# A change to a kernel

A Trainium2 kernel in raw Bass. Each change is traced through the code before it is run; then its result is given, and at the end why.

## The inputs

From the reference program:

~~~python
D_MODEL = 1024
BATCH = 1
SEQ = 512
DEPTH = 2
HEAD_DIM = 64
MLA_HEADS = 8
MLA_NOPE = 64
MLA_ROPE = 32
MLA_V = 64
MLA_Q_LORA = 384
MLA_KV_LORA = 256
ROPE_THETA = 10000.0
SWA_HEADS = 8
SWA_KV_HEADS = 2
SWA_WINDOW = 128
REL_BUCKETS = 32
REL_MAX_DIST = 128
FOX_HEADS = 16
D_FF = 4 * D_MODEL
D_PLE = 256
BLOCK_Q = 128
DN_ALPHA = (2 * DEPTH) ** 0.25
DN_BETA = (8 * DEPTH) ** -0.25
NORM_EPS = 1e-5
NEG_INF = -1e30
N_EVEN = (DEPTH + 1) // 2
N_ODD = DEPTH // 2
EVEN_SPLIT = (MLA_Q_LORA, MLA_KV_LORA, MLA_ROPE, SWA_HEADS * HEAD_DIM,
              SWA_KV_HEADS * HEAD_DIM, SWA_KV_HEADS * HEAD_DIM)
EVEN_IN = MLA_Q_LORA + MLA_KV_LORA + MLA_ROPE + (SWA_HEADS + 2 * SWA_KV_HEADS) * HEAD_DIM
EVEN_MIX = MLA_HEADS * MLA_V + SWA_HEADS * HEAD_DIM
ODD_SPLIT = (FOX_HEADS * HEAD_DIM, FOX_HEADS * HEAD_DIM, FOX_HEADS * HEAD_DIM, FOX_HEADS)
ODD_IN = 3 * FOX_HEADS * HEAD_DIM + FOX_HEADS
ODD_MIX = FOX_HEADS * HEAD_DIM
DEPTH_2 = 1
GLA_HEADS = 4
GLA_DK = 64
def setup_inputs(seed=0):
    out = dict(first_inputs(seed))
    for name, value in second_inputs(seed + 1).items():
        if name != "x":
            out[name + "_2"] = value
    return out
def setup_inputs(seed=0):
    import zlib
    import numpy as np
    out = dict(_drawn_inputs(seed))
    spreads = {}
    factors = {'ev_q_norm': 8.0,
     'ev_kv_norm': 8.0,
     'ev_sinks': 32.602,
     'ple_b_gate': 7.487,
     'b_gate_2': 8.0,
     'gla_norm_g_2': 7.882,
     'norm2_g_2': 4.797,
     'norm_f_g_2': 22.575,
     'rel_bias': 3.003}
    for name, (base, spread) in spreads.items():
        noise = np.random.default_rng([zlib.crc32(name.encode()), seed]).standard_normal(out[name].shape)
        drawn = base * np.exp(spread * noise) if base else spread * noise
        out[name] = __import__('jax').numpy.asarray(drawn.astype(out[name].dtype))
    for name, factor in factors.items():
        out[name] = (out[name] * factor).astype(out[name].dtype)
    return out
~~~

## The kernel

This version passes the check below. Parts that the changes do not touch are left out, as marked.

~~~python
from contextlib import ExitStack
import numpy as np
import concourse.bass as bass
from concourse import mybir
F32 = mybir.dt.float32
F32R = mybir.dt.float32r
ALU = mybir.AluOpType
ACT = mybir.ActivationFunctionType
P = 128
S = 512
T = S // P
D = 1024
KD = D // P
# ... lines 14 to 21 left out
HD = 64
MLA_H, SWA_H, FOX_H = 8, 8, 16
ROPE = 32
MLA_SCALE = (HD + ROPE) ** -0.5
# ... lines 26 to 30 left out
GLA_H, DK, DV, GCH = 4, 64, 128, 64
# ... lines 32 to 34 left out
STAGES = [("cq", 4), ("ckv", 4), ("qs", 4), ("kn", 1), ("uq", 3), ("vm", 1), ("out0", 8),
          ("up0", 32), ("down0", 32), ("ple0", 10),
          ("fox", 24), ("out1", 8), ("up1", 32), ("down1", 32), ("ple1", 10),
# ... lines 38 to 43 left out
WINDOW_AT = [0, 128, 384, 640]
CAUSAL_S = [(0, 0), (2, 0), (0, 128), (1, 0)]
WINDOW_S = [(0, 0), (0, 128), (1, 0), (1, 256)]
CAUSAL_ORDER = [(3, 1), (0, 3), (2, 3), (1, 4)]
WINDOW_ORDER = [(0, 2), (1, 2), (2, 4), (3, 4)]
CAUSAL_T = [0, 512, 1024, 896]
WINDOW_T = [0, 256, 512, 768]
LATENTS = (3, 4, 0, 1, 2)
CONST_ALL = 16 * 10
E_FIRST = 6
E_FOX = 12
FOX0 = 16
def kind_of(h):
    return "mla" if h < MLA_H else "swa" if h < FOX0 else "fox"
def block_order(kind):
    return WINDOW_ORDER if kind == "swa" else CAUSAL_ORDER
def item_slot(h):
    return h % 2 if h < MLA_H else h // 2 % 2
def prob_slots(h):
# ... lines 63 to 73 stand in the diff
def swa_head(h):
    j = (h - MLA_H) // 2
    return j + 4 * (h % 2)
def out_tile(h):
    return h // 2 if h < FOX0 else (h - FOX0) // 2
class Order:
    def __init__(self, engine, sem):
        self.engine, self.sem, self.n, self.extra = engine, sem, 0, 0
    def __call__(self, instruction):
        self.n += 1
        instruction.then_inc(self.sem, 1)
        self.engine.wait_ge(self.sem, self.n + self.extra)
    def mark(self, instruction):
        self.n += 1
        instruction.then_inc(self.sem, 1)
    def settled(self):
        self.engine.wait_ge(self.sem, self.n + self.extra)
    def stand(self):
        self.n += 1
# ... lines 93 to 104 left out
def program(nc, d, out):
    ctx = ExitStack()
    with ctx:
        def sb(name, shape, dt=F32, at=ctx):
            return at.enter_context(nc.sbuf_tensor(name, shape, dt))
        def sem(name):
            return ctx.enter_context(nc.semaphore(name))
        X = sb("X", [P, T, D])
        XTH = sb("XTH", [P, KD, S], F32R)
        XTL = sb("XTL", [P, KD, S], F32R)
# ... lines 115 to 135 left out
        PS = ctx.enter_context(nc.psum_tensor("PS", [P, 8, S], F32))
        PSF = PS[:, :, :].rearrange("p b n -> p (b n)")
# ... lines 138 to 143 left out
        ROT = sb("ROT", [P, 4, S], at=prepare)
# ... lines 145 to 150 left out
        SWR = sb("SWR", [P, KD, RANK], at=gates)
        SWH = sb("SWH", [P, KD, P], F32R, at=gates)
        SWL = sb("SWL", [P, KD, P], F32R, at=gates)
        ZT = sb("ZT", [RANK, S], at=gates)
        BF = sb("BF", [P, RANK], at=gates)
        LZ = sb("LZ", [P, T * RANK], at=gates)
        LA = sb("LA", [P, T * RANK], at=gates)
        LF = sb("LF", [P, T * RANK], at=gates)
        gates.close()
        attend = ExitStack()
        AQH = sb("AQH", [P, 2, S], F32R, at=attend)
        AQL = sb("AQL", [P, 2, S], F32R, at=attend)
        AKH = sb("AKH", [P, 2, S], F32R, at=attend)
        AKL = sb("AKL", [P, 2, S], F32R, at=attend)
        AVH = sb("AVH", [P, 2, T, P], F32R, at=attend)
        AVL = sb("AVL", [P, 2, T, P], F32R, at=attend)
        PTH = sb("PTH", [P, 2, 1280], F32R, at=attend)
        PTL = sb("PTL", [P, 2, 1280], F32R, at=attend)
# ... lines 169 to 175 stand in the diff
        VS = sb("VS", [P, T, P], at=first)
        BIAS = sb("BIAS", [P, SWA_H, 2 * P], at=first)
        GAIN = sb("GAIN", [P, 5], at=first)
        SINK = sb("SINK", [P, SWA_H], at=first)
        NSINK = sb("NSINK", [P, SWA_H], at=first)
        CMV = sb("CMV", [P, 8, 2], at=first)
        CBN = sb("CBN", [P, 8, 6], at=first)
        CSTD = sb("CSTD", [P, 8], at=first)
        CRS = sb("CRS", [P, 8], at=first)
        first.close()
        second = ExitStack()
        QF = sb("QF", [P, KD, S], at=second)
        KF = sb("KF", [P, KD, S], at=second)
        VF = sb("VF", [P, T, D], at=second)
        PB2 = sb("PB2", [P, 4, 1280], at=second)
        BC = sb("BC", [P, 2, S], at=second)
        CC_ROWS = sb("CC_ROWS", [RANK, S], at=second)
        CTOK = sb("CTOK", [P, T, RANK], at=second)
# ... lines 194 to 202 left out
        YN = HT[:, 16:24, :].rearrange("p (t k) n -> p t (k n)", t=T)
# ... lines 204 to 241 left out
        ST = sb("ST", [P, 2, 2 * DV], at=third)
        STH = sb("STH", [P, 2, 2, 2 * DV], F32R, at=third)
        STL = sb("STL", [P, 2, 2, 2 * DV], F32R, at=third)
        GN = sb("GN", [P, DV], at=third)
        OBN = sb("OBN", [P, GLA_H, 6], at=third)
        OMV = sb("OMV", [P, GLA_H, 2], at=third)
        OSTD = sb("OSTD", [P, GLA_H], at=third)
        ORS = sb("ORS", [P, GLA_H], at=third)
        decays = ExitStack()
        GL = sb("GL", [P, T, 2 * P], at=decays)
        GA = sb("GA", [P, T, 2 * P], at=decays)
        GLH = sb("GLH", [P, T, 2 * P], F32R, at=decays)
        GLL = sb("GLL", [P, T, 2 * P], F32R, at=decays)
        decays.close()
        narrow = ExitStack()
        _gl_ga = sb("KEEP_GL_GA", [P, 2 * T, 2 * P], at=narrow)
        TWH = sb("TWH", [P, KD, P], F32R, at=narrow)
        TWL = sb("TWL", [P, KD, P], F32R, at=narrow)
        narrow.close()
# ... lines 261 to 266 stand in the diff
        hi_split = sem("hi_split")
        lo_split = sem("lo_split")
        chunk_used = sem("chunk_used")
        const_landed = sem("const_landed")
        xs_landed = [sem(f"first_input_landed{j}") for j in range(4)]
        x_landed = sem("residual_landed")
        vec_landed = sem("vec_landed")
        gate_landed = sem("gate_landed")
        bias_out = sem("bias_out")
        bias_stored = sem("bias_stored")
        bias_landed = sem("bias_landed")
        idle_made = sem("idle_made")
        consts_made = sem("consts_made")
        xt_hi = sem("xt_hi")
        xt_ready = sem("xt_ready")
        yt_copied = sem("yt_copied")
        yt_ready = sem("yt_ready")
        bias_made = sem("bias_made")
        evac = sem("evacuated")
        lat_sq = sem("latent_squares")
        lat_std = sem("latent_std")
        lat_normed = sem("latent_normed")
        lat_turned = sem("latent_turned")
# ... lines 290 to 295 stand in the diff
        staged = sem("staged")
        vstaged = sem("values_staged")
        scored = sem("scored")
        masked = sem("masked")
        sunk = sem("sinks_exp")
        biased = sem("exp_biases")
        expd = sem("exponentials")
        summed = sem("exp_sums")
        normed = sem("normalised")
        last_normed = sem("last_normalised")
        turned = sem("probs_turned")
        pt_hi = sem("probs_hi")
        pt_lo = sem("probs_lo")
        o_ready = sem("head_out")
        o_hi = sem("head_out_hi")
        o_lo = sem("head_out_lo")
        bc_landed = [sem(f"bc_landed{j}") for j in range(2)]
        gates_logit = sem("fgate_logits")
        gates_ln = sem("fgate_ln")
# ... lines 315 to 366 left out
        def _(sp):
# ... lines 368 to 375 left out
            def load_row(h):
                if h == FOX0:
                    sp.wait_ge(rows_stored, 16)
                if h >= FOX0 + 2:
                    sp.wait_ge(masked, 4 * (h - 1))
                src = d["gate_rows"][h - FOX0:h - FOX0 + 1, :].to_broadcast([P, S])
                sp.dma_start(BC[:, h % 2, :], src).then_inc(bc_landed[h % 2], 16)
            over_chunks(sp, RAW, FIRST["fox"] + 19, load)
            load_row(FOX0)
            load_row(FOX0 + 1)
            over_chunks(sp, FIRST["fox"] + 19, FIRST["out1"] + RAW, load)
            for h in range(FOX0 + 2, FOX0 + FOX_H):
# ... lines 388 to 391 left out
                sp.dma_start(out[:, t, :], X[:, t, :]).then_inc(out_stored, 16)
            sp.wait_ge(out_stored, 16 * T)
        @block.gpsimd
        def _(pool):
            own = Order(pool, pool_own)
            def cut(i, j):
                pool.wait_ge(landed[j % RAW], 16 * (j // RAW + 1) + 16 * i)
                if j >= WS:
                    pool.wait_ge(chunk_used, j - WS + 1 + RAW * i)
                pool.sem_inc(hi_split, 1)
                pool.tensor_scalar(WH[:, j % WS, :], RW[:, j % RAW, :], 1.0, 1.0,
                                   ALU.mult, ALU.mult).then_inc(hi_split, 1)
                pool.wait_ge(hi_split, 2 * (j + 1) + 2 * RAW * i)
                pool.tensor_tensor(WL[:, j % WS, :], RW[:, j % RAW, :], WH[:, j % WS, :].bitcast(F32),
                                   ALU.subtract).then_inc(lo_split, 1)
            def stage(hi, lo, src, done):
                own(pool.tensor_scalar(hi, src, 1.0, 1.0, ALU.mult, ALU.mult))
                pool.tensor_tensor(lo, src, hi.bitcast(F32), ALU.subtract).then_inc(done, 1)
# ... lines 410 to 416 stand in the diff
            def stage_queries(s, q):
                stage(AQH[:, s, :], AQL[:, s, :], q, staged)
            def stage_values(s, v):
                stage(AVH[:, s, :, :], AVL[:, s, :, :], v, vstaged)
            def normalise(h):
                kind, s = kind_of(h), h % prob_slots(h)
                pool.wait_ge(summed, h + 1)
                at = (WINDOW_AT + [896]) if kind == "swa" else (CAUSAL_AT + [1280])
                for i in range(T - 1 if kind == "mla" else T):
                    p = probs(h)[:, at[i]:at[i + 1]]
                    x = pool.tensor_scalar(p, p, SM[:, s, i:i + 1], 1.0, ALU.mult, ALU.mult)
                x.then_inc(normed, 1)
            own(pool.memset(ONE[:, :], 1.0))
            for j in range(RAW):
                cut(0, j)
            over_chunks(pool, RAW, FIRST["out0"], cut)
            pool.wait_ge(plain_out, 4)
            pool.wait_ge(first_staged, 1)
            stage_mla(1)
            cut(0, FIRST["out0"])
            pool.wait_ge(plain_out, 6)
# ... lines 438 to 441 left out
            for s in range(15):
                h = s + 3
                if h < MLA_H:
# ... lines 445 to 448 left out
                elif h % 2 == 0 and h < FOX0:
                    pool.wait_ge(scored, 28 if h == MLA_H else 4 * (h - 2))
                    if h < MLA_H + 4:
                        stage_pair(h // 2 % 2, QS[:, (h - MLA_H) // 2, :], KS[:, :])
                    else:
                        stage_queries(h // 2 % 2, QS[:, (h - MLA_H) // 2, :])
# ... lines 455 to 460 left out
            c = FIRST["fox"] + 16
            over_chunks(pool, FIRST["out0"] + WS - 1, c + 3, cut)
            pool.wait_ge(evac, E_FOX - 3)
            stage(AQH[:, 0, :], AQL[:, 0, :], QF[:, 0, :], staged)
            cut(0, c + 3)
            stage(AKH[:, 0, :], AKL[:, 0, :], KF[:, 0, :], staged)
            cut(0, c + 4)
            stage(AQH[:, 1, :], AQL[:, 1, :], QF[:, 1, :], staged)
            cut(0, c + 5)
            stage(AKH[:, 1, :], AKL[:, 1, :], KF[:, 1, :], staged)
# ... lines 471 to 475 left out
            normalise(FOX0)
            for s in range(15):
                if s % 2 == 0 and s + 4 < FOX_H:
                    n = (s + 4) // 2
                    pool.wait_ge(scored, 4 * (FOX0 + s + 2))
                    stage_pair(n % 2, QF[:, n, :], KF[:, n, :])
                if s % 2:
                    n = (s + 1) // 2
                    if n >= 2:
                        pool.wait_ge(o_ready, FOX0 + 2 * n - 2)
                    stage_values(n % 2, VF[:, :, n * P:(n + 1) * P])
                normalise(FOX0 + s + 1)
            over_chunks(pool, FIRST["out1"] + WS - 1, CHUNKS, cut)
        @block.tensor
        def _(pe):
            def mm(o, a, b, start, stop):
                return pe.matmul(o, a, b, start=start, stop=stop)
            def occupy(bank, n):
                for _ in range(n):
                    mm(PS[:, bank, :].rearrange("p (t n) -> p t n", t=T), IDLE[:, :],
                       IDLE[:, :].unsqueeze(1).to_broadcast([P, T, P]), True, True)
            def mm3(o, ah, al, bh, bl, start, stop):
                mm(o, ah, bh, start, False)
                mm(o, ah, bl, False, False)
                return mm(o, al, bh, False, stop)
# ... lines 501 to 503 left out
            def features(c, bank, r=0, new=0, freed=None, steps=None):
                columns, k_tiles = (0, P, 2 * P, 3 * P), KD
                for k in range(k_tiles):
# ... lines 507 to 511 left out
                    for m, col in enumerate(columns):
# ... lines 513 to 515 left out
                        x = mm3(PS[:, bank + m, :], WH[:, cc % WS, w], WL[:, cc % WS, w],
                                XTH[:, k, :], XTL[:, k, :], k == 0, k == k_tiles - 1)
# ... lines 518 to 522 left out
            def tokens(c, bank, h=XTH, l=XTL, k_tiles=KD, new=0, steps=None, freed=None):
                for k in range(k_tiles):
# ... lines 525 to 529 left out
                    for t in range(T):
# ... lines 531 to 534 left out
                        x = mm3(PS[:, bank + t, :], h[:, k, ts], l[:, k, ts],
# ... lines 536 to 548 left out
            def wide_tile(t, c, h, l, first, last):
                ts = slice(t * P, (t + 1) * P)
                for n in range(2):
                    w = slice(UNIT * n, UNIT * (n + 1))
                    x = mm3(PS[:, 2 * t + n, :], h[:, ts], l[:, ts],
# ... lines 554 to 566 left out
                        pe.wait_ge(hi_split, 2 * (c + 2))
                        for n in range(2):
                            w = slice(UNIT * n, UNIT * (n + 1))
                            mm(PS[:, n, :], h[:, 0:P], WH[:, (c + 1) % WS, w], False, False)
                            mm(PS[:, n, :], l[:, 0:P], WH[:, (c + 1) % WS, w], False, False)
                        chunk(c + 1)
                        for n in range(2):
                            w = slice(UNIT * n, UNIT * (n + 1))
                            x = mm(PS[:, n, :], h[:, 0:P], WL[:, (c + 1) % WS, w], False, True)
                    else:
                        x = wide_tile(t, c + 1, *b, False, True)
                    x.then_inc(*((tile_done, 1) if t < T - 1 else (chunk_used, 2)))
            def outward(c, heads):
                for k in range(KD - 2):
                    wide(c + k, 0, XTH[:, k, :], XTL[:, k, :], k == 0,
                         late=(o_lo, heads) if k == 0 else None)
                wide_end(c + KD - 2, *((XTH[:, k, :], XTL[:, k, :]) for k in (KD - 2, KD - 1)))
            def qk(h):
                kind, s = kind_of(h), item_slot(h)
# ... lines 586 to 592 stand in the diff
                rows = slice(a, a + (96 if kind == "mla" else HD))
                for step, (i, _) in enumerate(block_order(kind)):
                    k0 = max(0, i - 1) * P if kind == "swa" else 0
                    n = (i + 1) * P - k0
# ... lines 597 to 604 stand in the diff
                        for j, _ in CAUSAL_ORDER[step - 1:step + 1]:
                            bank, col = CAUSAL_S[j]
                            diagonal = slice(col + j * P, col + (j + 1) * P)
                            x = mm(PS[:, bank, diagonal], IDENT_R[:, :], TRI_R[:, :], False, True)
                            x.then_inc(scored, 1)
            def turn(h):
                window = kind_of(h) == "swa"
                pe.wait_ge(normed, h + 1)
                if h < MLA_H:
                    pe.wait_ge(last_normed, h + 1)
                if h:
                    pe.wait_ge(pt_lo, h)
                at, to = (WINDOW_AT, WINDOW_T) if window else (CAUSAL_AT, CAUSAL_T)
                for i in range(T):
                    k0 = max(0, i - 1) if window else 0
                    for kb in range(k0, i + 1):
                        o = 3 * S + to[kb] + P * (i - kb)
                        p = at[i] + P * (kb - k0)
                        x = pe.transpose(PSF[:, o:o + P], probs(h)[:, p:p + P], IDENT[:, :])
                x.then_inc(turned, 1)
            def pv(h):
# ... lines 626 to 631 left out
                if window:
                    for kb in (0, 2, 1, 3):
                        n = min(2, T - kb) * P
                        p = slice(WINDOW_T[kb], WINDOW_T[kb] + n)
                        x = mm3(PS[:, bank, kb * P:kb * P + n], AVH[:, v, kb, :], AVL[:, v, kb, :],
                                PTH[:, s, p], PTL[:, s, p], kb == 0, kb == 3)
                else:
                    for kb in range(T):
                        n = S - kb * P
                        p = slice(CAUSAL_T[kb], CAUSAL_T[kb] + n)
                        x = mm3(PS[:, bank, kb * P:S], AVH[:, v, kb, :], AVL[:, v, kb, :],
                                PTH[:, s, p], PTL[:, s, p], kb == 0, kb == 3)
                x.then_inc(o_ready, 1)
            def attend(first):
# ... lines 646 to 652 left out
                for h in range(first, last + 1):
# ... lines 654 to 657 left out
                    if h == FOX0:
# ... lines 659 to 665 left out
            def boundary(b, embed=None):
# ... lines 667 to 670 left out
                for t in range(T):
# ... lines 672 to 688 left out
                    src = YN[:, t, :] if kind == "rms" else X[:, t, :]
                    for k in range(KD):
                        x = pe.transpose(PS[:, 2 * t + k // 4, P * (k % 4):P * (k % 4 + 1)],
                                         src[:, k * P:(k + 1) * P], IDENT[:, :])
# ... lines 693 to 716 left out
            def down(c, k_tiles, groups, g0, k0):
                order = (0, 1, 2, 3) if groups % 2 == 0 else (2, 3, 0, 1)
                pe.wait_ge(relued, g0 + groups - 1)
                def one(k, r):
                    pe.wait_ge(hs_ready, k0 + k + 1 + 4 * r)
# ... lines 722 to 731 left out
                pe.wait_ge(hs_ready, k0 + k_tiles - 1)
                wide_end(c + k_tiles - 2, *((HSH[:, k, :], HSL[:, k, :]) for k in (0, 1)),
                         parts_ready=k0 + k_tiles)
            def embed_tile(c, layer, half, t):
# ... lines 736 to 742 left out
                for k in range(PLE_K):
                    w = slice(UNIT * k, UNIT * (k + 1))
                    x = mm3(PS[:, t, :], EH[:, k, ts], EL[:, k, ts],
# ... lines 746 to 755 left out
            def biases(n):
# ... lines 757 to 761 left out
                for e in range(2):
                    h = 2 * n + e
                    x = mm(PS[:, 6 + e, 0:3 * P], REL[:, h:h + 1].to_broadcast([BUCKETS + 1, P]),
# ... lines 765 to 769 left out
            for k in range(KD):
# ... lines 771 to 774 left out
                for t in range(T):
                    ts = slice(t * P, (t + 1) * P)
                    mm3(PS[:, 4 + t, 0:Q_LORA], XTH[:, k, ts], XTL[:, k, ts],
                        WH[:, cc % WS, u:u + Q_LORA], WL[:, cc % WS, u:u + Q_LORA], k == 0, k == KD - 1)
                w = slice(u + Q_LORA, u + UNIT)
                x = mm3(PS[:, 0, :], WH[:, cc % WS, w], WL[:, cc % WS, w], XTH[:, k, :], XTL[:, k, :],
# ... lines 781 to 784 left out
            for k in range(KD):
# ... lines 786 to 788 left out
                for t in range(T):
# ... lines 790 to 792 left out
                    mm3(PS[:, 1 + t, 0:384], XTH[:, k, ts], XTL[:, k, ts],
                        WH[:, cc % WS, u:u + 384], WL[:, cc % WS, u:u + 384], k == 0, k == KD - 1)
                w = slice(u + 320, u + 448)
                x = mm3(PS[:, 5, :], WH[:, cc % WS, w], WL[:, cc % WS, w], XTH[:, k, :], XTL[:, k, :],
# ... lines 797 to 803 left out
            for k in range(KD):
# ... lines 805 to 807 left out
                for m in range(4):
# ... lines 809 to 811 left out
                    x = mm3(PS[:, (6 + m) % 8, :], WH[:, cc % WS, w], WL[:, cc % WS, w],
                            XTH[:, k, :], XTL[:, k, :], k == 0, k == KD - 1)
# ... lines 814 to 816 left out
            pe.wait_ge(lat_normed, 1)
            for n, f in enumerate(LATENTS):
                if n == 4:
                    pe.wait_ge(evac, 3)
                for t in range(T):
                    x = pe.transpose(PS[:, 2 + n, t * P:(t + 1) * P], CQ[:, t, f * P:(f + 1) * P], IDENT[:, :])
                x.then_inc(lat_turned, 1)
            pe.wait_ge(lat_lo, 2)
            chunk(FIRST["kn"])
            for k in range(2):
                for m in range(4):
                    w = slice(UNIT * k + P * m, UNIT * k + P * (m + 1))
                    x = mm3(PS[:, m, :], WH[:, FIRST["kn"] % WS, w], WL[:, FIRST["kn"] % WS, w],
                            CTH[:, 3 + k, :], CTL[:, 3 + k, :], k == 0, k == 1)
            x.then_inc(chunk_used, 1)
            for n in range(6):
                half, k = n // 3, n % 3
                cc, u = FIRST["uq"] + n // 2, UNIT * (n % 2)
# ... lines 835 to 840 stand in the diff
                    chunk(cc)
                for m in range(4):
                    w = slice(u + P * m, u + P * (m + 1))
                    x = mm3(PS[:, 4 * (1 - half) + m, :], WH[:, cc % WS, w], WL[:, cc % WS, w],
                            CTH[:, k, :], CTL[:, k, :], k == 0, k == 2)
                if n % 2:
                    x.then_inc(chunk_used, 1)
                elif n == 2:
                    x.then_inc(queries_out, 1)
            pe.wait_ge(plain_out, 4)
            pe.wait_ge(evac, 4)
            tokens(FIRST["vm"], 4, CTH[:, 3:5, :], CTL[:, 3:5, :], 2)
            pe.wait_ge(plain_out, 5)
            pe.wait_ge(evac, 5)
            attend(0)
            def block_end(b, name_out, name_up, name_down, groups, g0, k_tiles, k0):
                outward(FIRST[name_out], 16 if b == 0 else 32)
                boundary(b)
                hidden(FIRST[name_up], groups, g0, b + 2)
                down(FIRST[name_down], k_tiles, groups, g0, k0)
# ... lines 861 to 864 left out
            chunk0 = FIRST["fox"]
            features(chunk0, 0, new=4)
            def forget_logits(_):
                pe.wait_ge(evac, 7)
                pe.wait_ge(gates_z, 1)
                for k in range(KD):
                    x = mm3(PS[:, 0, :], SWH[:, k, :], SWL[:, k, :], XTH[:, k, :], XTL[:, k, :],
# ... lines 872 to 902 left out
            tokens(chunk0 + 20, 4, steps=[[], [(first_scores, FOX0)], [(qk, FOX0 + 1)], []])
            attend(FOX0)
# ... lines 905 to 910 left out
            def low_rank(_):
                pe.wait_ge(evac, 13)
                pe.wait_ge(gla_prep, 1)
                for k in range(KD):
                    x = mm3(PS[:, 2, :], TWH[:, k, :], TWL[:, k, :], XTH[:, k, :], XTL[:, k, :],
# ... lines 916 to 934 left out
            def score(t):
# ... lines 936 to 940 left out
                for h in range(GLA_H):
                    rows, p = slice(DK * (h % 2), DK * (h % 2 + 1)), h // 2
                    mm3(PS[:, 4 + h % 2, P * p:P * (p + 1)], KIH[rows, p, :], KIL[rows, p, :],
                        QIH[rows, p, :], QIL[rows, p, :], True, True)
# ... lines 945 to 947 left out
            def key_values(t):
# ... lines 949 to 951 left out
                for e in range(2):
                    rows = slice(GCH * e, GCH * (e + 1))
                    for p in range(2):
                        w = slice(2 * DV * p, 2 * DV * (p + 1))
                        x = mm3(PS[:, 6 + e, w], KTH[rows, P * p:P * (p + 1)], KTL[rows, P * p:P * (p + 1)],
                                VH[rows, t, w], VL[rows, t, w], True, True)
                x.then_inc(gla_kv, 1)
            def output(t):
                pe.wait_ge(gla_states, t + 1)
                for p in range(2):
                    w = slice(2 * DV * p, 2 * DV * (p + 1))
                    for e in range(2):
                        mm3(PS[:, 6, w], QEH[:, e, p, :], QEL[:, e, p, :],
                            STH[:, e, p, :], STL[:, e, p, :], e == 0, False)
                    for h in (2 * p, 2 * p + 1):
                        w = slice(DV * h, DV * (h + 1))
                        x = mm3(PS[:, 6, w], SMH[:, w], SML[:, w], VH[:, t, w], VL[:, t, w],
# ... lines 969 to 992 left out
            for k in (4, 5):
                wide(c + k, 0, XTH[:, k, :], XTL[:, k, :], False)
            wide_end(c + 6, *((XTH[:, k, :], XTL[:, k, :]) for k in (6, 7)))
# ... lines 996 to 999 left out
        def _(ve):
            own = Order(ve, ve_own)
            M, A, SUB, MAX, MIN = ALU.mult, ALU.add, ALU.subtract, ALU.max, ALU.min
            def spread(ap, n, at=1):
                shape = list(ap.shape)
                return ap.unsqueeze(at).to_broadcast(shape[:at] + [n] + shape[at:])
# ... lines 1006 to 1008 left out
            for j in range(4):
                w = slice(2 * j, 2 * j + 2)
                ve.wait_ge(xt_hi, j + 1)
                ve.tensor_tensor(XTL[:, w, :], XS[:, w, :], XTH[:, w, :].bitcast(F32), SUB).then_inc(xt_ready, 2)
# ... lines 1013 to 1021 left out
            for t in range(T):
                ve.bn_stats(CBN[:, t, :], CQ[:, t, 0:Q_LORA])
            for n in range(4):
                ve.wait_ge(bias_made, n + 1)
                ve.tensor_scalar(QM[:, 2 * n:2 * n + 2, 0:3 * P], PS[:, 6:8, 0:3 * P], -1.0, None,
                                 M).then_inc(bias_out, 1)
            ve.wait_ge(chunk_used, FIRST["qs"])
            rope_k, rope_s = ROPET[HD:96, :], ROPET[96:P, :]
            ve.tensor_copy(VS[:, :, :], PS[:, 1:5, KV_LORA:384])
            ve.tensor_tensor(ROT[HD:96, 0, :], PS[HD:96, 5, :], rope_k, M)
            ve.tensor_tensor(ROT[HD:96, 1, :], PS[96:P, 5, :], rope_s, M)
            ve.tensor_copy(CQ[:, :, Q_LORA:], PS[:, 1:5, 0:KV_LORA]).then_inc(evac, 1)
            ve.wait_ge(evac, 2)
            ve.tensor_tensor(ROT[HD:96, 2, :], ROT[HD:96, 0, :], ROT[HD:96, 1, :], A).then_inc(k_rotated, 1)
            for t in range(T):
                x = ve.bn_stats(CBN[:, T + t, :], CQ[:, t, Q_LORA:])
            own(x)
            for j in range(8):
                x = ve.bn_aggr(CMV[:, j, :], CBN[:, j, :])
# ... lines 1041 to 1046 stand in the diff
                w = slice(0, Q_LORA) if j < T else slice(Q_LORA, Q_LORA + KV_LORA)
                x = ve.tensor_scalar(CQ[:, j % T, w], CQ[:, j % T, w], CRS[:, j:j + 1], None, M)
            x.then_inc(lat_normed, 1)
            ve.wait_ge(chunk_used, FIRST["kn"])
            ve.tensor_scalar(QS[:, 2:4, :], PS[:, 0:2, :], -HD ** -0.5, None, M)
            ve.tensor_scalar(QS[:, 0:2, :], PS[:, 6:8, :], -HD ** -0.5, None, M).then_inc(evac, 1)
            for n, f in enumerate(LATENTS):
# ... lines 1054 to 1059 stand in the diff
                b, hs = slice(4 * (1 - half), 4 * (1 - half) + 4), slice(4 * half, 4 * half + 4)
                own.mark(ve.scalar_tensor_tensor(ROT[HD:96, :, :], PS[96:P, b, :], -MLA_SCALE,
                                                 spread(rope_s, 4), M, M))
                ve.scalar_tensor_tensor(QM[HD:96, hs, :], PS[HD:96, b, :], -MLA_SCALE, spread(rope_k, 4),
                                        M, M).then_inc(evac, 1)
                own.settled()
                ve.wait_ge(evac, 4 + half)
            def rope_sum(h, n):
                q = QM[HD:96, h:h + n, :]
                return ve.tensor_tensor(q, q, ROT[HD:96, h % 4:h % 4 + n, :], A)
            ve.wait_ge(queries_out, 1)
# ... lines 1071 to 1080 stand in the diff
            def sums(h):
                kind, s = kind_of(h), h % prob_slots(h)
                ve.wait_ge(expd, 4 * (h + 1))
                if kind == "swa":
                    ve.wait_ge(sunk, h - 7)
                    own(ve.tensor_tensor(SM[:, s, :], SM[:, s, :], ES[:, s, :], A))
                ve.reciprocal(SM[:, s, :], SM[:, s, :]).then_inc(summed, 1)
            def mask(h):
                kind, s = kind_of(h), h % prob_slots(h)
                if h >= FOX0 + 4:
                    ve.wait_ge(turned, h - 3)
                elif h >= 3:
                    ve.wait_ge(turned, min(h - 2, FOX0))
                if kind == "fox":
                    ve.wait_ge(bc_landed[h % 2], 16 * ((h - FOX0) // 2 + 1))
                for i, in_bank in block_order(kind):
                    n = min(i + 1, 2) * P if kind == "swa" else (i + 1) * P
                    at = (WINDOW_AT if kind == "swa" else CAUSAL_AT)[i]
                    bank, col = (WINDOW_S if kind == "swa" else CAUSAL_S)[i]
                    init = 3e38
                    if kind == "mla":
# ... lines 1102 to 1112 left out
            def exp_bias(h):
                if h >= FOX0:
                    s = h % prob_slots(h)
                    ve.wait_ge(masked, 4 * (h + 1))
                    cq = CTOK[:, :, h - FOX0:h - FOX0 + 1]
                    nb, mn = (v[:, s, :].unsqueeze(2) for v in (NB, MN))
                    own(ve.tensor_tensor(nb, mn, cq, SUB))
                    ve.tensor_tensor(nb, nb, cq, A).then_inc(biased, 1)
            def probs_lo(h):
                n = 896 if kind_of(h) == "swa" else 1280
                ve.wait_ge(pt_hi, h + 1)
                ve.tensor_tensor(PTL[:, h % 2, 0:n], PSF[:, 3 * S:3 * S + n],
                                 PTH[:, h % 2, 0:n].bitcast(F32), SUB).then_inc(pt_lo, 1)
            def out_lo(h):
                rows, tile = slice(HD * (h % 2), HD * (h % 2 + 1)), out_tile(h)
                ve.wait_ge(o_hi, h + 1)
                ve.tensor_tensor(XTL[rows, tile, :], PS[rows, 6 + h % 2, :],
                                 XTH[rows, tile, :].bitcast(F32), SUB).then_inc(o_lo, 1)
# ... lines 1131 to 1159 left out
            def boundary(b, end, embedding_layer=None):
# ... lines 1161 to 1194 left out
                if embedding_layer is not None:
                    ve.wait_ge(emb_hi, embedding_layer + 1)
                    ve.tensor_tensor(EL[:, :, :], ER[:, :, :], EH[:, :, :].bitcast(F32), SUB).then_inc(emb_ready, 1)
# ... lines 1198 to 1203 left out
                if b < 7:
                    for k in range(KD):
# ... lines 1206 to 1216 left out
                        own(ve.tensor_copy(XTH[:, k, :], YT[:, k, :]))
                        ve.tensor_tensor(XTL[:, k, :], YT[:, k, :], XTH[:, k, :].bitcast(F32),
                                         SUB).then_inc(xt_ready, 1)
# ... lines 1220 to 1258 left out
            def split_tile(k, r=0):
                h = HT[:, k + 2 * r, :]
                own(ve.tensor_copy(HSH[:, k % 2, :], h))
                ve.tensor_tensor(HSL[:, k % 2, :], h, HSH[:, k % 2, :].bitcast(F32), SUB).then_inc(hs_ready, 1)
# ... lines 1263 to 1307 left out
            def pad_parts(hi, lo, src, done):
                for v in (hi, lo):
                    ve.memset(v[:, :, RANK:].bitcast(F32), 0.0)
                own(ve.tensor_copy(hi[:, :, 0:RANK], src[:, :, :]))
                ve.tensor_tensor(lo[:, :, 0:RANK], src[:, :, :], hi[:, :, 0:RANK].bitcast(F32), SUB).then_inc(done, 1)
            ve.wait_ge(fox_landed, 48)
            pad_parts(SWH, SWL, SWR, gates_z)
            c = FIRST["fox"]
            ve.wait_ge(chunk_used, c + 4)
            ve.tensor_scalar(QF[:, 0:4, :], PS[:, 0:4, :], -HD ** -0.5, None, M).then_inc(evac, 1)
# ... lines 1318 to 1325 left out
            ve.scalar_tensor_tensor(LF[:, :], LZ[:, :], 0.0, LA[:, :], MIN, SUB).then_inc(gates_log, 1)
            ve.wait_ge(chunk_used, c + 8)
            ve.tensor_scalar(QF[:, 4:8, :], PS[:, 4:8, :], -HD ** -0.5, None, M).then_inc(evac, 1)
# ... lines 1329 to 1337 left out
            attend(FOX0)
# ... lines 1339 to 1366 left out
            ve.tensor_tensor(VL[:, :, :], PS[:, 4:8, :], VH[:, :, :].bitcast(F32), SUB).then_inc(evac, 1)
            ve.wait_ge(gla_act, 1)
            own(ve.scalar_tensor_tensor(gl, gl, 0.0, ga, MIN, SUB))
            own(ve.tensor_scalar(gl, gl, 1.0 / GATE_NORM, None, M))
            own(ve.tensor_copy(GLH[:, :, :], GL[:, :, :]))
            ve.tensor_tensor(GLL[:, :, :], GL[:, :, :], GLH[:, :, :].bitcast(F32), SUB).then_inc(gla_prep, 1)
# ... lines 1373 to 1376 left out
            ve.tensor_tensor(by_chunk(KK[:, :, :]), ends.to_broadcast([P, 2, NCH, GCH]),
                             by_chunk(BT[:, :, :]), SUB).then_inc(gla_prep, 1)
            for n, (o, src) in enumerate(((QI, QG), (KI, KG), (KK, KG))):
                ve.wait_ge(gla_act, n + 2)
                x = ve.tensor_tensor(o[:, :, :], o[:, :, :], src, M)
            own(x)
            def operands(t):
# ... lines 1384 to 1386 left out
                ve.tensor_tensor(KIL[:, :, :], KI[:, :, w], KIH[:, :, :].bitcast(F32), SUB)
                ve.tensor_tensor(QIL[:, :, :], QI[:, :, w], QIH[:, :, :].bitcast(F32), SUB).then_inc(gla_ops, 1)
            def cut_scores(t):
# ... lines 1390 to 1392 left out
                causal = CHUNKTRI[:, :].unsqueeze(1).unsqueeze(1).to_broadcast([P, 2, 2, P])
# ... lines 1394 to 1397 left out
                ve.tensor_tensor(KTL[:, :], PS[:, 5, 2 * P:4 * P], KTH[:, :].bitcast(F32), SUB)
                own.settled()
                ve.tensor_tensor(SML[:, :], SMF[:, :], SMH[:, :].bitcast(F32), SUB).then_inc(gla_cut, 1)
# ... lines 1401 to 1406 left out
            def states(t):
                ve.wait_ge(gla_kv, t + 1)
                for e in range(2):
                    own(ve.tensor_copy(STH[:, e, :, :], ST[:, :, :]))
                    x = ve.tensor_tensor(STL[:, e, :, :], ST[:, :, :], STH[:, e, :, :].bitcast(F32), SUB)
# ... lines 1412 to 1416 left out
                    for p in range(2):
                        for j in range(2):
                            rows, w = slice(DK * j, DK * (j + 1)), slice(DV * j, DV * (j + 1))
                            x = ve.scalar_tensor_tensor(
                                ST[rows, p, w], ST[rows, p, w], DEC[rows, p, 2 * t + e:2 * t + e + 1],
                                PS[rows, 6 + e, 2 * DV * p + DV * j:2 * DV * p + DV * (j + 1)], M, A)
# ... lines 1423 to 1440 left out
            def output_lo(t):
                ve.wait_ge(gla_hi, t + 1)
                w = slice(t * P, (t + 1) * P)
                ve.tensor_tensor(OL[:, :, w], PS[:, 5, :].rearrange("p (f n) -> p f n", f=4),
                                 OH[:, :, w].bitcast(F32), SUB).then_inc(out_cut, 1)
# ... lines 1446 to 1472 left out
            for f in range(T):
                ve.wait_ge(conv_hi, f + 1)
                ve.tensor_tensor(XTL[:, 4 + f, :], CV[:, f, :], XTH[:, 4 + f, :].bitcast(F32), SUB).then_inc(conv_lo, 1)
# ... lines 1476 to 1480 left out
        def _(act):
# ... lines 1482 to 1487 left out
                load(XS[:, w, :], d["xt"][:, w, :], xs_landed[j])
            for j in range(4):
                w = slice(2 * j, 2 * j + 2)
                act.wait_ge(xs_landed[j], 16)
                act.copy(XTH[:, w, :], XS[:, w, :]).then_inc(xt_hi, 1)
            load(ONEHOT[:, :], d["onehot"], const_landed)
            load(REL[:, :], d["rel"], const_landed)
            load(IDENT[:, :], d["ident"], const_landed)
            load(MASKROW[:, :], d["maskrow"], const_landed)
            load(CHUNKTRI[:, :], d["chunktri"], const_landed)
            load(ROPET[:, :], d["rope"], const_landed)
            load(GAIN[:, :], d["gains"], const_landed)
            load(GAINS[:, :, :], d["gain_cols"], const_landed)
            load(BIASES[:, :, :], d["bias_cols"], const_landed)
            load(SINK[:, :], d["sinks"].to_broadcast([P, SWA_H]), const_landed)
            load(X[:, :, :], d["x"], x_landed)
            act.wait_ge(bias_out, 4)
            act.dma_start(d["bias_rows"], QM[:, :, 0:3 * P]).then_inc(bias_stored, 16)
# ... lines 1506 to 1520 stand in the diff
                    act.wait_ge(chunk_used, FIRST["uq"] + 3)
                else:
                    act.wait_ge(queries_out, 1)
                act.activation(QM[0:HD, 4 * half:4 * half + 4, :], PS[0:HD, b, :], F.Copy,
                               scale=-MLA_SCALE).then_inc(plain_out, 1)
            act.wait_ge(chunk_used, FIRST["out0"])
            act.copy(VM[:, :, :], PS[:, 4:8, :]).then_inc(plain_out, 1)
            def exps(h):
                kind, s = kind_of(h), h % prob_slots(h)
                at = (WINDOW_AT + [896]) if kind == "swa" else (CAUSAL_AT + [1280])
                bias = NB if kind == "fox" else MN
                if kind == "fox":
                    act.wait_ge(biased, h + 1 - FOX0)
                for done, (i, _) in enumerate(block_order(kind)):
                    if kind != "fox":
                        act.wait_ge(masked, 4 * h + done + 1)
                    p = probs(h)[:, at[i]:at[i + 1]]
                    act.activation(p, p, F.Exp, bias=bias[:, s, i:i + 1], scale=-1.0,
# ... lines 1539 to 1542 left out
            def normalise_last(h):
                if h < MLA_H:
# ... lines 1545 to 1548 left out
            def probs_hi(h):
# ... lines 1550 to 1553 left out
                act.copy(PTH[:, h % 2, 0:n], PSF[:, 3 * S:3 * S + n]).then_inc(pt_hi, 1)
            def out_hi(h):
                rows, tile = slice(HD * (h % 2), HD * (h % 2 + 1)), out_tile(h)
                act.wait_ge(o_ready, h + 1)
                act.copy(XTH[rows, tile, :], PS[rows, 6 + h % 2, :]).then_inc(o_hi, 1)
            def attend(first):
# ... lines 1560 to 1562 left out
                if first == FOX0:
                    act.wait_ge(chunk_used, FIRST["fox"] + 24)
                    act.copy(VF[:, :, UNIT:], PS[:, 4:8, :]).then_inc(evac, 1)
# ... lines 1566 to 1577 left out
            def vectors(b):
                n = BOUND[b][2]
                load(G[:, 0, :], d["gain_rows"][n:n + 1, :].to_broadcast([P, D]), vec_landed)
                if BOUND[b][1] == "layer":
                    load(G[:, 1, :], d["bias_vecs"][n:n + 1, :].to_broadcast([P, D]), vec_landed)
            def boundary(b):
# ... lines 1584 to 1594 left out
                def copy_out(t, ks=slice(0, KD)):
                    act.wait_ge(x_turned, 4 * b + t + 1)
                    src = PSF[:, D * t:D * (t + 1)].rearrange("p (k n) -> p k n", k=KD)
                    act.copy(YT[:, ks, t * P:(t + 1) * P], src[:, ks, :]).then_inc(yt_copied, 1)
# ... lines 1599 to 1621 left out
            def embedding_inputs(layer, tiles_split):
                act.wait_ge(hs_ready, tiles_split)
                load(ER[:, :, :], d["pt"][layer], gate_landed)
                load(BG[:, :], d["gate_bias"][layer:layer + 1, :].to_broadcast([P, D]), gate_landed)
                act.wait_ge(gate_landed, 32 * (layer + 1))
                act.copy(EH[:, :, :], ER[:, :, :]).then_inc(emb_hi, 1)
# ... lines 1628 to 1643 left out
            load(BF[:, :], d["b_forget"].to_broadcast([P, RANK]), fox_landed)
# ... lines 1645 to 1650 left out
            attend(FOX0)
# ... lines 1652 to 1664 left out
            load(GN[:, :], d["gla_gain"].to_broadcast([P, DV]), gla_const)
# ... lines 1666 to 1677 left out
            def copy_banks(o, chunks):
                act.wait_ge(chunk_used, chunks)
                for m in range(4):
                    act.copy(o[:, m, :], PS[:, m, :]).then_inc(mix_out, 1)
            def output_out(t):
                act.wait_ge(gla_out, t + 1)
                act.copy(OT[:, t, :], PS[:, 6, :]).then_inc(out_copied, 1)
# ... lines 1685 to 1687 left out
            def output_hi(t):
                act.wait_ge(out_turned, t + 1)
                act.copy(OH[:, :, t * P:(t + 1) * P],
# ... lines 1691 to 1700 left out
            for f in range(T):
                act.wait_ge(conv_done, f + 1)
                act.copy(XTH[:, 4 + f, :], CV[:, f, :]).then_inc(conv_hi, 1)
# ... lines 1704 to 1722 left out
def stream_of(i):
# ... lines 1724 to 1727 left out
    q_s = pairs(q_s.reshape(D, SWA_H, HD), 1).reshape(D, 512)
# ... lines 1729 to 1731 left out
    uq = i["ev_w_uq"][0].reshape(Q_LORA, MLA_H, HD + ROPE)
    uq = np.concatenate([uq, swap(uq[..., HD:])], -1).reshape(Q_LORA, MLA_H * P)
    ukv = i["ev_w_ukv"][0].reshape(KV_LORA, MLA_H, 2, HD)
# ... lines 1735 to 1737 left out
    wo = np.concatenate([wo[:512], pairs(wo[512:].reshape(SWA_H, HD, D), 0).reshape(512, D)], 0)
# ... lines 1739 to 1777 left out
def kernel(**inputs):
# ... lines 1779 to 1807 left out
    rows = nc.dram_tensor("bias_rows", (P, SWA_H, 3 * P), F32, kind="Internal").ap()
    d["bias_rows"] = rows
    pitch = SWA_H * 3 * P
    d["bias_skew"] = bass.AP(tensor=rows.tensor, offset=P - 1,
                             ap=[[pitch - 1, P], [3 * P, SWA_H], [1, 2 * P]])
    d["gate_rows"] = nc.dram_tensor("gate_rows", (RANK, S), F32, kind="Internal").ap()
# ... lines 1814 to 1817 left out
~~~

## The check

Each version is built for the chip and then run in the instruction-level simulator with its race detector on. The run must end, and the outputs must be finite and agree with the reference within bounds. A version can fail by a data race, a semaphore race, a deadlock, NaN or inf, wrong values, a read of memory that it has not written, or a refusal by the build. The simulator fills memory that was never written with NaN and refuses most reads of bytes that still belong to an earlier tile. The race detector takes semaphore waits and drains, with what follows from them, as order. Queue order serves between TensorE's matmuls and transposes, except in the row-tile case below; on another engine it does not order a compute instruction's write after an earlier compute instruction's read, whatever the distance. It also counts as data races, when nothing orders them, two engines on one PSUM bank and 32-partition quadrant, reads included; two matmuls from different row tiles of one tiling mode into one bank and quadrant; and two Pool instructions in which different Q7 cores both read or both write the same 16 partitions, the cores being counted from each operand's start partition. A wait on an engine's compute instruction covers its earlier compute instructions. Most reads of SBUF or PSUM bytes last written under another tensor's name are refused, padding included.

## Change 1, to the kernel above

~~~diff
--- before.py
+++ after.py
@@ -63,11 +63,11 @@
     return 3 if h < FOX0 else 4
 def staged_count(h):
     if h < MLA_H:
-        return 2 * h
+        return h
     pair = (h - MLA_H) // 2
     if h < FOX0:
-        return 2 * MLA_H + (0, 2, 3, 4)[pair]
-    return 2 * MLA_H + 4 + 2 * ((h - FOX0) // 2 + 1)
+        return MLA_H + 1 + (0, 2, 3, 4)[pair]
+    return MLA_H + 5 + 2 * ((h - FOX0) // 2 + 1)
 def vstaged_count(h):
     pair = h // 2
     return min(pair + 1, 6) if h < FOX0 else pair - 1
@@ -169,7 +169,7 @@
         first = ExitStack()
         PB1 = sb("PB1", [P, 3, 1280], at=first)
         QM = sb("QM", [P, MLA_H, S], at=first)
-        KM = sb("KM", [P, MLA_H, S], at=first)
+        KMH = sb("KMH", [P, MLA_H, S], F32R, at=first)
         VM = sb("VM", [P, T, 512], at=first)
         QS = sb("QS", [P, T, S], at=first)
         KS = sb("KS", [P, S], at=first)
@@ -261,6 +261,8 @@
         OH = sb("OH", [P, 4, S], F32R, at=third)
         OL = sb("OL", [P, 4, S], F32R, at=third)
         third.close()
+        def key_lo(h, n=1):
+            return (XTH if h < T else XTL)[:, T + h % T:T + h % T + n, :]
         def probs(h):
             return (PB1 if h < FOX0 else PB2)[:, h % prob_slots(h), :]
         landed = [sem(f"raw_landed{j}") for j in range(RAW)]
@@ -290,6 +292,9 @@
         lat_hi = sem("latent_hi")
         lat_lo = sem("latent_lo")
         k_rotated = sem("k_rotated")
+        k_turned_hi = sem("k_rotated_hi")
+        k_turned_lo = sem("k_rotated_lo")
+        keys_lo = sem("keys_lo")
         queries_out = sem("queries_out")
         plain_out = sem("plain_out")
         first_staged = sem("first_staged")
@@ -410,7 +415,6 @@
             def stage_mla(h):
                 s = h % 2
                 stage(AQH[0:96, s, :], AQL[0:96, s, :], QM[0:96, h, :], staged)
-                stage(AKH[0:96, s, :], AKL[0:96, s, :], KM[0:96, h, :], staged)
             def stage_pair(s, q, k):
                 stage(AQH[:, s, :], AQL[:, s, :], q, staged)
                 stage(AKH[:, s, :], AKL[:, s, :], k, staged)
@@ -586,7 +590,8 @@
                 if h:
                     pe.wait_ge(staged, staged_count(h))
                 else:
-                    pe.wait_ge(first_staged, 2)
+                    pe.wait_ge(first_staged, 1)
+                    pe.wait_ge(keys_lo, 4)
                 if h:
                     pe.wait_ge(masked, 4 * h)
                 a = 0 if kind == "mla" else HD * (h % 2)
@@ -597,8 +602,11 @@
                     bank, col = (WINDOW_S if kind == "swa" else CAUSAL_S)[i]
                     q = slice(i * P, (i + 1) * P)
                     o = PS[:, bank, col:col + n]
-                    x = mm3(o, AQH[rows, s, q], AQL[rows, s, q], AKH[rows, s, k0:k0 + n],
-                            AKL[rows, s, k0:k0 + n], True, kind != "fox")
+                    if kind == "mla":
+                        kh, kl = KMH[rows, h, 0:n], key_lo(h)[rows, 0, 0:n]
+                    else:
+                        kh, kl = AKH[rows, s, k0:k0 + n], AKL[rows, s, k0:k0 + n]
+                    x = mm3(o, AQH[rows, s, q], AQL[rows, s, q], kh, kl, True, kind != "fox")
                     if kind != "fox":
                         x.then_inc(scored, 1)
                     elif step % 2:
@@ -835,6 +843,7 @@
                 if k == 0:
                     if half:
                         pe.wait_ge(plain_out, 3)
+                        pe.wait_ge(keys_lo, 4)
                     else:
                         pe.wait_ge(lat_lo, 5)
                 if n % 2 == 0:
@@ -1041,6 +1050,9 @@
             own(x)
             own(ve.tensor_tensor(CMV[:, :, 0], CMV[:, :, 0], CMV[:, :, 0], M))
             ve.tensor_tensor(CMV[:, :, 1], CMV[:, :, 0], CMV[:, :, 1], A).then_inc(lat_sq, 1)
+            ve.wait_ge(k_turned_hi, 1)
+            ve.tensor_tensor(key_lo(0)[HD:96, 0, :], ROT[HD:96, 2, :], KMH[HD:96, 0, :].bitcast(F32),
+                             SUB).then_inc(k_turned_lo, 1)
             ve.wait_ge(lat_std, 1)
             own(ve.reciprocal(CRS[:, :], CSTD[:, :]))
             for j in range(8):
@@ -1054,6 +1066,12 @@
                 ve.wait_ge(lat_hi, n + 1)
                 ve.scalar_tensor_tensor(CTL[:, f, :], PS[:, 2 + n, :], GAIN[:, f:f + 1],
                                         CTH[:, f, :].bitcast(F32), M, SUB).then_inc(lat_lo, 1)
+            for e in range(2):
+                ve.wait_ge(plain_out, 2 + e)
+                for m in range(0, T, 2):
+                    h = 2 * m + e
+                    ve.tensor_tensor(key_lo(h, 3)[0:HD, 0::2, :], PS[HD * e:HD * (e + 1), m:m + 2, :],
+                                     KMH[0:HD, h:h + 3:2, :].bitcast(F32), SUB).then_inc(keys_lo, 1)
             ve.wait_ge(bias_landed, 16)
             ve.wait_ge(plain_out, 1)
             def rope(half):
@@ -1071,10 +1089,9 @@
             rope(0)
             own(rope_sum(0, 4))
             ve.wait_ge(plain_out, 4)
-            for hi, lo, src in ((AQH, AQL, QM), (AKH, AKL, KM)):
-                own(ve.tensor_copy(hi[0:96, 0, :], src[0:96, 0, :]))
-                ve.tensor_tensor(lo[0:96, 0, :], src[0:96, 0, :], hi[0:96, 0, :].bitcast(F32),
-                                 SUB).then_inc(first_staged, 1)
+            own(ve.tensor_copy(AQH[0:96, 0, :], QM[0:96, 0, :]))
+            ve.tensor_tensor(AQL[0:96, 0, :], QM[0:96, 0, :], AQH[0:96, 0, :].bitcast(F32),
+                             SUB).then_inc(first_staged, 1)
             ve.wait_ge(chunk_used, FIRST["uq"] + 3)
             rope(1)
             own(rope_sum(4, 2))
@@ -1506,15 +1523,22 @@
             act.wait_ge(bias_stored, 16)
             load(BIAS[:, :, :], d["bias_skew"], bias_landed)
             act.wait_ge(k_rotated, 1)
-            act.copy(KM[HD:96, :, :], ROT[HD:96, 2, :].unsqueeze(1).to_broadcast([96 - HD, MLA_H, S])).then_inc(plain_out, 1)
+            act.copy(KMH[HD:96, 0, :], ROT[HD:96, 2, :]).then_inc(k_turned_hi, 1)
             act.wait_ge(lat_sq, 1)
             act.activation(CSTD[:, :], CMV[:, :, 1], F.Sqrt, bias=EPS[:, 0:1]).then_inc(lat_std, 1)
+            def spread_key(o, i, n):
+                return act.copy(o, i.bitcast(F32).unsqueeze(1).to_broadcast([96 - HD, n, S]))
+            act.wait_ge(k_turned_hi, 1)
+            spread_key(KMH[HD:96, 1:, :], KMH[HD:96, 0, :], MLA_H - 1)
+            act.wait_ge(k_turned_lo, 1)
+            spread_key(XTH[HD:96, T + 1:, :], key_lo(0)[HD:96, 0, :], T - 1)
+            spread_key(XTL[HD:96, T:, :], key_lo(0)[HD:96, 0, :], T).then_inc(plain_out, 1)
             for n, f in enumerate(LATENTS):
                 act.wait_ge(lat_turned, n + 1)
                 act.activation(CTH[:, f, :], PS[:, 2 + n, :], F.Copy, scale=GAIN[:, f:f + 1]).then_inc(lat_hi, 1)
             act.wait_ge(chunk_used, FIRST["uq"])
             for e in range(2):
-                act.copy(KM[0:HD, e::2, :], PS[HD * e:HD * (e + 1), 0:4, :]).then_inc(plain_out, 1)
+                act.copy(KMH[0:HD, e::2, :], PS[HD * e:HD * (e + 1), 0:4, :]).then_inc(plain_out, 1)
             for half in range(2):
                 b = slice(4 * (1 - half), 4 * (1 - half) + 4)
                 if half:
~~~

### Trace

**Step 1. The hunks, in order.**
- `staged_count`: MLA gives h instead of 2h, SWA gives 9 plus the pair term, FOX gives 13 plus 2 per pair.
- `KM` (F32) becomes `KMH` (F32R), with the same shape `[P, 8, 512]`.
- New `key_lo(h, n)`: tiles 4..7 of `XTH` for h 0..3, tiles 4..7 of `XTL` for h 4..7.
- New semaphores `k_turned_hi`, `k_turned_lo`, `keys_lo`.
- Pool: the key half of `stage_mla` is removed.
- PE `qk`: head 0 waits `first_staged` 1 and `keys_lo` 4. MLA operands become `KMH` and `key_lo`.
- PE uq loop: half 1 also waits `keys_lo` 4.
- Vector: a write of rows 64..95 of `key_lo(0)` after `lat_sq`, then four subtractions for rows 0..63 after the latent parts. Head 0 now stages only the query.
- Scalar: the rotated key goes to `KMH` head 0, then is spread to the other heads and to the low tiles. Two `KMH` copies replace the `KM` ones.

**Step 2. The staged count.** Does the new count match the increments? Each `stage` call gives one. Heads 1..7 now give 7 in place of 14. Head 8 stages a pair: 7+2 = 9, and the function gives 8+1+0 = 9. Head 10 gives 11, head 12 gives 12, head 14 gives 13. FOX0 gives 8+5+2 = 15 = 13+2. MLA head 1 waits 1 and head 7 waits 7. `first_staged` now rises once, and both printed waiters, Pool and `qk`, ask for 1. The counts agree.

**Step 3. Shapes of the new subtractions.** For e=0, m=0, h=0: `key_lo(0, 3)` is `XTH` tiles 4..6, and step 2 gives 4 and 6. The source is banks 0..1, and `KMH[0:64, 0:3:2]` is heads 0 and 2. For e=1, m=2, h=5: `XTL` tiles 5..7 give 5 and 7, from banks 2..3 on rows 64..127, with `KMH[0:64, 5:8:2]` being heads 5 and 7. All are `[64, 2, 512]`, and head 2m+e sits in bank m, as in the Scalar copy `e::2`. Only one tensor input comes from PSUM, which is legal on the Vector engine. The new spread covers 32 partitions starting at 64 on both sides. Shapes and rules hold.

**Step 4. PSUM sharing.** Does Vector meet Scalar in a bank and quadrant? After `plain_out` 2 Vector reads rows 0..63 of banks 0..3 while Scalar copies rows 64..127. These are different quadrants, which the Trainium skill's PSUM page allows. After `plain_out` 3 Vector reads rows 64..127, and Scalar has moved on to banks 4..7 for half 0. PE writes banks 0..3 in half 1 only after `keys_lo` 4. That place is ordered.

**Step 5. Who still reads `XTH` tile 4 when `key_lo(0)` is written?** The Vector write is:
`ve.tensor_tensor(key_lo(0)[HD:96, 0, :], ROT[HD:96, 2, :], ...)`, that is `XTH[64:96, 4, :]`.

The chunk numbers come from `STAGES`: cq takes chunks 0..3, ckv 4..7, qs 8..11, kn 12. So `FIRST["qs"]` = 8 and `FIRST["kn"]` = 12. The convention is confirmed by `ve.wait_ge(chunk_used, FIRST["kn"])`, which stands before the read of the qs banks 6, 7, 0, 1.

PE's third loop, over k = 0..7, issues `mm3(PS[:, (6 + m) % 8, :], WH..., WL..., XTH[:, k, :], XTL[:, k, :], ...)`. At two k per chunk, k=0 is in chunk 8, k=4 in chunk 10, and k=7 in chunk 11. It reads all 128 partitions of `XTH` tile 4 at k=4, rows 64..95 included.

**Step 6. What has Vector waited for by then?** In program order:
- `bias_made` 1..4;
- `chunk_used` 8, the end of ckv;
- `evac` 2, and its own orders through `lat_sq`;
- `k_turned_hi` 1.

The wait for `chunk_used` 12 stands after `lat_normed`, thus later than the new write. The first two place only chunks 0..7 behind Vector.

Could `k_turned_hi` carry the order? Scalar raises it after `bias_out` 4, `bias_stored` 16 and `k_rotated` 1. `k_rotated` comes from Vector after `evac` 2. The new wait of PE on `lat_normed` side does not help either: `pe.wait_ge(lat_normed, 1)` holds PE back, not Vector.

Could `evac` 2 come from something after qs? PE waits `evac` 3 at n == 4 for the bank that Vector's `QS` evacuation frees, and rope raises 4 and 5. So `evac` 2 is the `CQ` copy itself, on Vector.

**Step 7. Could `bias_made` 4 imply the end of qs?** The `biases` matmuls write banks 6 and 7. The qs loop accumulates in those banks from k=0 to k=7, and Vector reads them only after `lat_normed`. A bias matmul inside qs would destroy the sum, and one after it would destroy the result before its read. So the biases precede qs on PE, and `bias_made` 4 says nothing of k=4. The left-out lines inside the PE loop can only delay PE; every wait between `chunk_used` 8 and the new write on Vector and its Scalar partner is printed.

**Step 8. The same question for Scalar.** After `k_turned_lo` 1, `spread_key(XTH[HD:96, T + 1:, :], ...)` writes `XTH` tiles 5..7 and `spread_key(XTL[HD:96, T:, :], ...)` writes `XTL` tiles 4..7. Its previous waits are `lat_sq`, `k_turned_hi` and `k_turned_lo`, all from before `lat_normed`. The first wait of Scalar that follows qs is `lat_turned`, after these writes. PE reads those tiles at k = 4..7, so the same hole opens there.

**Step 9. Does timing hide it?** The qs loop has 8×4×3 = 96 matmuls of 512 columns. At about 0.2 µs each that is some 20 µs, and k=4 begins about halfway. The write needs some small Vector work and the bias store, a few microseconds. It may well land before k=4, so SWA queries would also be computed from key bytes. Either way the two accesses have no order.

**Step 10. Remaining places.** The lower tiles are later overwritten by the head outputs. SWA head 8 has `out_tile` 4, and `out_hi(8)` waits `o_ready` 9, after PE's `qk(7)` in queue order. MLA outputs use tiles 0..3 only. That reuse is safe. `KMH` rows 64..95 and 0..63 are covered before `keys_lo` 4, through `plain_out`.

**Step 11. Weighing.** Counts, shapes and PSUM sharing hold. The early low-part writes into `XTH` and `XTL` tiles 4..7 are unordered with the qs matmuls that still read them, on every schedule. The detector should report a data race on SBUF first; wrong values would stand behind it.

Verdict before the run: it fails with a data race (chance of passing: 4 in 100).

### Result

The version failed with a data race.

~~~text
RaceCondition: Single-core race (core 0)
READ(XTH) without proper synchronization with prior op WRITE(XTH) which is DVE instruction #41, but this READ is only synchronized with DVE instructions through #25.
Prior Instruction I-8484 : DVE TensorTensor wait:S[k_rotated_hi]>=1 out=[dt.float32r@XTH_set+264192:[[4096, 32], [1, 512]]] in=[dt.float32@ROT_set+132096:[[2048, 32], [1, 512]], dt.float32@KMH_set+262144:[[4096, 32], [1, 512]]] op=AluOpType.subtract  update:S[k_rotated_lo]++1
Current Instruction I-1185 :  PE Matmult wait:S[lo_split]>=11 out=[dt.float32@PS_set+3072:[[4096, 128], [1, 512]]] in=[dt.float32r@XTH_set+2048:[[4096, 128], [1, 512]], dt.float32r@WH_set:[[2048, 128], [1, 128]]] start_tensor_calc=False stop_tensor_calc=False tile_size=(128, 128) tile_position=(0, 0) 
~~~

## Trying a fix

Step 5 found it: DVE #41 (I-8484) waits `k_rotated_hi`, and PE's I-1185 reads `XTH` at 2048 = tile 4. Vector needs `chunk_used` 12 first. Placing the write behind its existing wait also orders Scalar's spreads, step 8's hole, through `k_turned_lo`.

~~~diff
--- before.py
+++ after.py
@@ -1051,7 +1051,4 @@
             own(ve.tensor_tensor(CMV[:, :, 0], CMV[:, :, 0], CMV[:, :, 0], M))
             ve.tensor_tensor(CMV[:, :, 1], CMV[:, :, 0], CMV[:, :, 1], A).then_inc(lat_sq, 1)
-            ve.wait_ge(k_turned_hi, 1)
-            ve.tensor_tensor(key_lo(0)[HD:96, 0, :], ROT[HD:96, 2, :], KMH[HD:96, 0, :].bitcast(F32),
-                             SUB).then_inc(k_turned_lo, 1)
             ve.wait_ge(lat_std, 1)
             own(ve.reciprocal(CRS[:, :], CSTD[:, :]))
@@ -1063,4 +1060,7 @@
             ve.tensor_scalar(QS[:, 2:4, :], PS[:, 0:2, :], -HD ** -0.5, None, M)
             ve.tensor_scalar(QS[:, 0:2, :], PS[:, 6:8, :], -HD ** -0.5, None, M).then_inc(evac, 1)
+            ve.wait_ge(k_turned_hi, 1)
+            ve.tensor_tensor(key_lo(0)[HD:96, 0, :], ROT[HD:96, 2, :], KMH[HD:96, 0, :].bitcast(F32),
+                             SUB).then_inc(k_turned_lo, 1)
             for n, f in enumerate(LATENTS):
                 ve.wait_ge(lat_hi, n + 1)
~~~

All writes of the low tiles now follow `chunk_used` 12. No wait cycle shows: Scalar raises `lat_std` before it waits for `k_turned_lo`, and PE's turns need only `lat_normed` and `evac` 3. `ROT` stays intact until rope, which waits `plain_out` 1. No count or space changes. The remaining risk is a second fault in the new key path or in left-out lines that the first race hid. Chance of passing: 85 in 100.

The patched version passed the check.

The run confirms that the moved write and the spreads pass without race or wait cycle; the patched version was not run on a chip. It is a cure and keeps the whole change. It gives up the overlap of the low-part write and its spreads with qs, and `lat_hi`, which already stood behind the spreads on Scalar, now also stands behind Vector's wait for `chunk_used` 12 and its `QS` copies. By the printed lines, a `chunk_used` wait for `FIRST["kn"]` at the old place would also give the order, but it would hold `lat_normed` back behind qs; it was not run.

## Why change 1 failed

The deciding rule is the check's and the message's: without a wait or a drain, or what follows from them, work on two engines has no order. Before the change the rotated key went to the separate buffer `KM`, so no early write touched the `XTH` and `XTL` tiles of qs. The skill's overview page likewise calls unsynchronised access to the same memory a real hazard, so a chip would be exposed to wrong queries (not run).

The trace in hindsight. The forecast was right. Steps 5 and 6 decided the case, and the message confirms the read and that the write ran ahead of it. One detail of step 6 is false: it calls `pe.wait_ge(lat_normed, 1)` a new wait, but the change does not add that line. Its conclusion that this wait holds back PE and not Vector is right.

Step 7 placed the bias matmuls by inference, with that call site left out. The message settles its doubt, since the write ran before the read at k=4, which could not happen if `bias_made` 4 implied the end of qs. Step 9's timing was an estimate; the message names the write as prior to the read at k=4.

Step 8 named a second hole, the Scalar spreads into `XTH` tiles 5..7 and `XTL` tiles 4..7. The message does not name it, and the patched version closes it through `k_turned_lo`, with no line of Scalar changed. No run tested that hole alone. The counts, shapes and reuse in steps 2, 3, 4 and 10 fit the patched version, which keeps those lines.

To carry over. When a change parks new data in a buffer that another engine still streams as an operand, find that buffer's last reader and check that a wait covering it stands before the first new write on each writing engine. When such a write is moved later, check that its consumer's wait does not stand ahead of work that the writer now waits for.
